# A change to a kernel

A Trainium2 kernel in Tile. Each change is traced through the code before it is run; then its result is given, and at the end why.

## The inputs

From the reference program:

~~~python
D_MODEL = 1024
BATCH = 1
SEQ = 2048
DEPTH = 1
GRID_W = 64
CTX_LEN = 256
D_MIX = D_MODEL
RET_DIM = 64
RET_WIDTH = D_MIX // 2
RET_HEADS = RET_WIDTH // RET_DIM
RWKV_DIM = 64
RWKV_WIDTH = D_MIX - RET_WIDTH
RWKV_HEADS = RWKV_WIDTH // RWKV_DIM
DECAY_LORA = 64
ICLR_LORA = 64
GATE_LORA = 128
CHUNK = 128
CONV_W = 3
N_EXPERTS = 16
EC_CAPACITY = 2
D_EXPERT = D_MODEL
ROPE_BASE = 10000.0
NORM_EPS = 1e-6
RWKV_GN_EPS = 64e-5
RET_COLS = 5 * RET_WIDTH
RWKV_SPLITS = (RWKV_WIDTH, RWKV_WIDTH, RWKV_WIDTH, DECAY_LORA, DECAY_LORA, ICLR_LORA, GATE_LORA, GATE_LORA)
RWKV_COLS = sum(RWKV_SPLITS)
D_IN = RET_COLS + RWKV_COLS
kernel_name = 'hybrid_retention_rwkv7_ecmoe_dit_layer'
_drawn_inputs = setup_inputs
def setup_inputs(seed: int = 0) -> dict:
    key = jax.random.key(seed)
    ks = jax.random.split(key, 24)
    nrm = lambda k, shape, s: s * jax.random.normal(k, shape, jnp.float32)
    L, D, W, E, F = DEPTH, D_MODEL, RWKV_WIDTH, N_EXPERTS, D_EXPERT
    return {
        'x': nrm(ks[0], (BATCH, SEQ, D), 1.0),
        'c': nrm(ks[1], (BATCH, D), 1.0),
        'ctx': nrm(ks[2], (BATCH, CTX_LEN, D), 1.0),
        'c_ctx': nrm(ks[3], (D,), 1.0),
        'w_mod': nrm(ks[4], (L, D, 6 * D), 0.5 * D ** -0.5),
        'b_mod': nrm(ks[5], (L, 6 * D), 0.02),
        'norm_gains': 1.0 + nrm(ks[6], (L, 4, D), 0.1),
        'w_in': nrm(ks[7], (L, D, D_IN), D ** -0.5),
        'rwkv_conv': jnp.array([0.3, 1.0, 0.3], jnp.float32)[None, :, None] + nrm(ks[8], (L, CONV_W, RWKV_COLS), 0.05),
        'rwkv_w0': jnp.linspace(-6.0, -1.0, W, dtype=jnp.float32) + nrm(ks[9], (L, 2, W), 0.1),
        'rwkv_w2': nrm(ks[10], (L, 2, DECAY_LORA, W), 0.5 * DECAY_LORA ** -0.5),
        'rwkv_a0': nrm(ks[11], (L, W), 0.1),
        'rwkv_a2': nrm(ks[12], (L, ICLR_LORA, W), 0.5 * ICLR_LORA ** -0.5),
        'rwkv_g2': nrm(ks[13], (L, 2, GATE_LORA, W), GATE_LORA ** -0.5),
        'rwkv_k_k': 0.85 + nrm(ks[14], (L, W), 0.05),
        'rwkv_k_a': 1.0 + nrm(ks[15], (L, W), 0.05),
        'rwkv_r_k': nrm(ks[16], (L, W), 0.1),
        'rwkv_lnx_w': 1.0 + nrm(ks[17], (L, W), 0.1),
        'rwkv_lnx_b': nrm(ks[18], (L, W), 0.02),
        'w_out': nrm(ks[19], (L, D_MIX, D), D_MIX ** -0.5),
        'w_router': nrm(ks[20], (L, D, E), D ** -0.5),
        'w_gate': nrm(ks[21], (L, E, D, F), D ** -0.5),
        'w_up': nrm(ks[22], (L, E, D, F), D ** -0.5),
        'w_down': nrm(ks[23], (L, E, F, D), F ** -0.5),
    }
def setup_inputs(seed=0):
    import zlib
    import numpy as np
    out = dict(_drawn_inputs(seed))
    spreads = {}
    factors = {'rwkv_lnx_b': 6.423}
    for name, (base, spread) in spreads.items():
        noise = np.random.default_rng([zlib.crc32(name.encode()), seed]).standard_normal(out[name].shape)
        drawn = base * np.exp(spread * noise) if base else spread * noise
        out[name] = __import__('jax').numpy.asarray(drawn.astype(out[name].dtype))
    for name, factor in factors.items():
        out[name] = (out[name] * factor).astype(out[name].dtype)
    return out
~~~

## The kernel

This version passes the check below. Parts that the changes do not touch are left out, as marked.

~~~python
from contextlib import ExitStack
import numpy as np
import concourse.bass as bass
import concourse.tile as tile
from concourse import mybir
from concourse._compat import with_exitstack
F32 = mybir.dt.float32
F32R = mybir.dt.float32r
BF16 = mybir.dt.bfloat16
I32 = mybir.dt.int32
AF = mybir.ActivationFunctionType
OP = mybir.AluOpType
# ... lines 13 to 18 left out
W = 512
KT = 8
# ... lines 21 to 60 left out
    same = p[:, None] // 8 == p[None, :] // 8
# ... lines 62 to 68 left out
def body(ctx: ExitStack, tc, a, out, scratch, stop=None, only=None):
# ... lines 70 to 85 left out
    g.bk = scratch("s_bk", [4, 128, NTOK // 128, 4, 64])
# ... lines 87 to 92 left out
    g.rb = scratch("s_rb", [T // 128, 128, 256])
# ... lines 94 to 106 left out
    vec, act, pool = Ordered(nc.vector), Ordered(nc.scalar), Ordered(nc.gpsimd)
# ... lines 108 to 110 left out
    def columns_phase():
        with ExitStack() as es:
# ... lines 113 to 123 left out
            u.s1 = s1 = one.tile([128, KT, 2], F32, name="s1")
# ... lines 125 to 163 left out
            def turned(tiles, n, k, turn=turn):
                pt = pps.tile([128, 512], F32, name="ht", bufs=2)
                for i, xt in enumerate(tiles):
# ... lines 167 to 182 left out
            def merged(segs):
                r = []
                for s, t0, n in segs:
                    if r and r[-1][0] == s and r[-1][1] + r[-1][2] == t0:
                        r[-1] = (s, r[-1][1], r[-1][2] + n)
                    else:
                        r.append((s, t0, n))
# ... lines 190 to 195 left out
            def edges(segs, hi, lo):
                c0 = 0
                for s, t0, n in merged(segs):
                    for tok, col in ((t0 - 1, c0), (t0 + n, c0 + 1 + n)):
                        for i, dst in enumerate((hi, lo)):
# ... lines 201 to 206 left out
            def store(s, t0, m, c, hi, lo):
                for j in range(0, m, 128):
                    n_ = ((T if s else 0) + t0 + j) // 128
                    for i, x in enumerate((hi, lo)):
                        nc.gpsimd.dma_start(out=g.hT[n_, :, i], in_=x[:, :, c + j:c + j + 128])
            def prepare(segs, hi, lo):
# ... lines 213 to 220 left out
                for i, (s, t0, m, c) in enumerate(todo):
# ... lines 222 to 234 left out
            for j, (s, t0, m, c) in enumerate(steps(PARTS[0])):
                if j < WM:
                    wm.append(pool.tile([128, KT, 256], F32, name="wm", bufs=WM))
# ... lines 238 to 254 left out
            for j in range(8):
                if j >= WM:
                    wm.append(pool.tile([128, KT, 256], F32, name="wm", bufs=WM))
# ... lines 258 to 281 left out
            nc.vector.tensor_add(sh1, pv[:, 0:8], bb[:, 0:8, None].to_broadcast([128, 8, 2]))
            nc.vector.tensor_add(s1, pv[:, 8:16], bb[:, 8:16, None].to_broadcast([128, 8, 2]))
            nc.vector.tensor_scalar(s1, s1, 1.0, None, op0=OP.add)
            nc.vector.tensor_mul(s1, s1, prm[:, P_G:P_G + 8, None].to_broadcast([128, 8, 2]))
# ... lines 286 to 291 left out
            nc.vector.tensor_mul(hf, ph, s1[:, :, 0:1].to_broadcast([128, KT, 4]))
            nc.vector.tensor_add(hf, hf, sh1[:, :, 0:1].to_broadcast([128, KT, 4]))
# ... lines 294 to 309 left out
            for i, segs in enumerate(PARTS):
                pieces, c0 = [], 0
                for j, (s, t0, n) in enumerate(segs):
                    if j and len(merged(segs)) > 1:
                        c0 += 2
                    pieces.append((s, t0, n, c0))
# ... lines 316 to 353 left out
    def u_cols(u, hi, lo, pieces, prep, rows, hooks):
# ... lines 355 to 379 left out
        def conv(w, wc, m, pi, prow, dst):
            h, l = w
            s, t0, n, c0 = pieces[pi]
            for o in range(0, n, 256):
                ps = pps.tile([128, 258], F32, name="pu", bufs=3)
                cs_ = slice(c0 + o, c0 + o + 258)
                for k in range(KT):
                    for j, (x, y) in enumerate(((h, hi), (l, hi), (h, lo))):
# ... lines 388 to 398 left out
        def later(cost, step):
            queue.append((clock[0] + 1, cost, step))
# ... lines 401 to 420 left out
        def rates(wt, pi, tp):
# ... lines 422 to 434 left out
            for hp in range(4):
                for d, dst in enumerate((g.sf, g.sb)):
# ... lines 437 to 473 left out
        def column(wt, j, nm, hp, pi):
# ... lines 475 to 498 left out
            def turned():
# ... lines 500 to 503 left out
                nc.vector.tensor_add(bt[:, :n // 128], ps[:, :n // 128],
                                     lnb[:, None, hcols].to_broadcast([128, n // 128, 128]))
# ... lines 506 to 522 left out
                    bks[hp] = tp.tile([128, 6, 4, 64], F32, name="bk")
# ... lines 524 to 531 left out
    WM = 3
    U_BUDGET = 1.5
    halves = lambda x: x.rearrange("p (m z t) -> p m z t", z=2, t=64)
    def k_piece(u, k, ic, bk, hp, c, n, tp, pps, later):
        sq = tp.tile([128, 512], F32, name="sq", bufs=2)
        nc.scalar.activation(sq[:, :n], k, AF.Square, scale=prm[:, P_KK + hp:P_KK + hp + 1])
        def norms():
# ... lines 539 to 547 left out
            nc.vector.tensor_copy(rs.rearrange("p m (h e) -> p m h e", e=HD)[:, :m], rn[:, :m, :, None].to_broadcast([128, m, 2, HD]))
# ... lines 549 to 567 left out
    def early_loads():
# ... lines 569 to 571 left out
        first.cum, first.bk = box[:, 0:1024], box[:, 1024:3072]
# ... lines 573 to 586 left out
        nc.vector.memset(start.rearrange("p (n t) -> p n t", t=C)[:, :, 0:1], 0.0)
        first.e = box[:, 5056:6096]
        first.w = [box[:, 6096 + 16 * i:6112 + 16 * i].rearrange("p (s c) -> p s c", c=4) for i in range(3)]
    def early_decays():
        ar = first.ring[:, 0].rearrange("p (z t) -> p z t", z=2)
        decays(nc.vector, nc.scalar, 0, first.cum, ar, first.w[0], True)
        decays_b(nc.vector, first.bk.rearrange("p (n o t) -> p n o t", o=4, t=C), first.cum)
    v16 = lambda x: x.rearrange("p (n t) -> p n t", t=C)
# ... lines 595 to 609 left out
    def decays_b(vec, bk, cum):
        v4 = lambda x: x.rearrange("p (n z t) -> p n z t", z=2, t=C)
# ... lines 612 to 615 left out
    C = 64
# ... lines 617 to 620 left out
    if not only:
        columns_phase()
    elif only == "s":
        early_loads()
        early_decays()
    if stop == "u":
        hold.close()
        return
    g.y = scratch("s_y", [2, T, W])
    SLOTS = 12
    RAWS = 3
    def rwkv():
        with ExitStack() as es:
            one = es.enter_context(tc.tile_pool(name="s1", bufs=1, reuse_waits="tile"))
            pps = es.enter_context(tc.tile_pool(name="sp", bufs=1, space=PSUM, reuse_waits="tile"))
            sc = first.scan
            masks = [sc[:, 0:128], sc[:, 128:256]]
            half = sc[:, 384:386]
            Y = [one.tile([128, 16, C], F32, name=f"y{d}") for d in range(2)]
            Dn = one.tile([128, 16, 32], F32, name="D")
            pc = pps.tile([128, 3, 2, 4, C], F32, name="pC", bufs=1)
            held = ExitStack()
            turn_ = [0]
            def stage():
                turn_[0] += 1
                return first.stage[(turn_[0] + 3) % 7]
            ready, columns = ret_columns(es, held)
            Z = [None, None]
            H = [slice(0, 64), slice(64, 128)]
            hc = lambda h: slice(64 * h, 64 * h + 64)
            v16 = lambda x: x.rearrange("p (n t) -> p n t", t=C)
            END = object()
            ended = []
            def fill(n):
                for i in range(n):
                    step = next(columns, END)
                    if step is END:
                        ended.append(True)
                        break
                    if step:
                        return n - i - 1
                return 0
            class Job:
                def __init__(self, n, d, col, rows, store, is_ctx, last):
                    self.n = n
                    self.d, self.col, self.rows, self.store, self.ctx, self.last = d, col, rows, store, is_ctx, last
                    self.rev = (lambda x: x[:, ::-1]) if d else (lambda x: x)
                    self.o2 = (1, 0) if d else (0, 1)
                def loads(self):
                    d, col = self.d, self.col
                    def load(src, x):
                        nc.sync.dma_start(out=x.rearrange("p (h t) -> p h t", h=4),
                                          in_=src[:, :, col:col + NB].rearrange("h p t -> p h t"))
                    self.cum, self.ar = first.cum, first.ring[:, self.n % 3].rearrange("p (z t) -> p z t", z=2)
                    if self.n:
                        load((g.sf, g.sb)[d], self.cum)
                        load(g.nkk, self.ar[:, 0])
                    if not self.ctx:
                        load(g.r, self.ar[:, 1])
                def loads_b(self):
                    col = self.col
                    if not self.n:
                        self.bk = first.bk.rearrange("p (n o t) -> p n o t", o=4, t=C)
                        return
                    self.bk = one.tile([128, 8, 4, C], F32, name="bk")
                    nc.sync.dma_start(out=self.bk.rearrange("p (h m) o t -> p h (m o t)", m=2),
                                      in_=g.bk[:, :, col // 128:col // 128 + 2].rearrange("h p m o t -> p h (m o t)"))
                def decays(self):
                    self.e, self.w = first.e, first.w[self.n % 3]
                    if self.n:
                        decays(vec, act, self.d, self.cum, self.ar, self.w, self.ctx)
                    self.r = self.ar[:, 1].rearrange("p (s c t) -> p s c t", c=4, t=C)
                    self.av = self.ar.rearrange("p z (s c t) -> p s c z t", c=4, t=C)
                def decays_b(self):
                    if self.n:
                        decays_b(vec, self.bk, self.cum)
                    self.bkv = self.bk.rearrange("p (s m) (q y) t -> p s m q (y t)", m=2, q=2)
                    self.ab = one.tile([128, 2, 2, 8, C], F32, name="ab")
                    self.rb = {}
                def product(self, m, q):
# ... lines 701 to 707 stand in the diff
                            mm(ps[hh][:, s, 0:64 * nz], self.bkv[H[hh], s, m, q, :],
                               self.av[H[hh], s, 2 * m + q, 0:nz, :], start=True, stop=True)
                    for z in range(nz):
                        for hh in range(2):
                            o = self.rb[m, q][:, hh:8:2, :] if z else self.ab[:, q, m, hh:8:2, :]
# ... lines 713 to 719 stand in the diff
                        vec.transpose(out=self.xp[r], in_=self.rev(src)[:, :, None, :].to_broadcast([32, 32, 2, 16]))
                def inverses(self, j0, j1):
                    if j0 == 31:
                        self.dm = one.tile([128, 512], F32, name="dm")
                        nc.gpsimd.memset(self.dm, 0.0)
                        for z in range(2):
                            nc.gpsimd.tensor_copy(self.dm[:, 16 * z:496 + 16 * z:33], half[:, z:z + 1].to_broadcast([128, 16]))
                    dm = self.dm.rearrange("p (s r) -> p s r", r=16)
                    ma = self.xp.rearrange("p (t j) -> p t j", j=32)
                    ma = ma[:, :, ::-1] if self.d else ma
                    for j in range(j0, j1, -1):
# ... lines 731 to 738 stand in the diff
                    for b in (1 - d, d):
                        r, t = slice(64 * q + 32 * b, 64 * q + 32 * b + 32), slice(32 * b, 32 * b + 32)
                        o = y[r, :, t].rearrange("p u t -> p t u")
                        vec.transpose(out=self.rev(o), in_=dm[r, :, ::-1] if d else dm[r])
                    vec.transpose(out=Dn[r].rearrange("p u c -> p (u c)"), in_=y[r, :, t])
                def values(self):
                    self.uv = one.tile([128, 2, 2, W], F32, name="uv", bufs=2)
                    for q in range(2):
                        for m in range(2):
                            c = 2 * m + q
                            nc.sync.dma_start(out=self.uv[64 * (1 - q):64 * (1 - q) + 64, q, m, :],
                                              in_=self.rows[64 * c:64 * c + 64, :])
                    self.bkt = {}
                def copies_a(self):
                    self.at = one.tile([128, 2, 4, 128], F32, name="at")
                    for m in range(2):
                        ps = pps.tile([128, 4, 128], F32, name="pD", bufs=2)
                        for s in range(4):
                            turn(ps[:, s, :], self.av[:, s, 2 * m:2 * m + 2, 0, :], ident)
                        act.copy(out=self.at[:, m], in_=ps)
                def copies_b(self, m, q):
                    t = self.bkt[m, q] = stage().rearrange("p (s t) -> p s t", s=4)
                    ps = pps.tile([128, 4, 128], F32, name="pD", bufs=2)
                    for s in range(4):
                        turn(ps[:, s, :], self.bkv[:, s, m, q, :], ident)
                    act.copy(out=t, in_=ps)
                def solve(self):
                    ab, uv = self.ab, self.uv
                    def unit(fn, m):
                        ps = pps.tile([128, 8, C], F32, name="pD", bufs=2)
                        for h in range(8):
                            for q in range(2):
                                fn(ps[H[q], h, :], q, h)
                        return ps
                    f0, y = {}, Y[self.d]
                    for m in range(2):
                        ps = unit(lambda o, q, h: mm(o, ab[H[1 - q], q, m, h, :], uv[H[1 - q], q, m, hc(h)],
                                                     start=True, stop=True), m)
                        f0[m] = one.tile([128, 8, C], F32, name="f0", bufs=2)
                        act.copy(out=f0[m], in_=ps)
                        yield
                    er, lr = ([slice(64 * q + 32 * b, 64 * q + 32 * b + 32) for q in range(2)] for b in (self.d, 1 - self.d))
                    lt = slice(32 - 32 * self.d, 64 - 32 * self.d)
                    qt = one.tile([128, 16, 32], F32, name="qt")
                    ps = pps.tile([128, 16, 32], F32, name="pD", bufs=2)
                    for u in range(16):
                        for q in range(2):
                            mm(ps[lr[q], u, :], ab[er[q], q, u // 8, u % 8, lt], Dn[er[q], u, :], start=True, stop=True)
                    for q in range(2):
                        act.copy(out=qt[lr[q]], in_=ps[lr[q]])
                    yield
                    ps = pps.tile([128, 16, 32], F32, name="pD", bufs=2)
                    for u in range(16):
                        for q in range(2):
                            mm(ps[er[q], u, :], qt[lr[q], u, :], y[lr[q], u, lt], start=True, stop=True)
                    for q in range(2):
                        act.copy(out=y[er[q], :, lt], in_=ps[er[q]])
                    yield
                    for m in range(2):
                        ps = unit(lambda o, q, h: mm(o, y[H[q], 8 * m + h, :], f0[m][H[q], h, :], start=True, stop=True), m)
                        for q in range(2):
                            act.copy(out=uv[H[q], q, m, :], in_=ps[H[q]].rearrange("p h t -> p (h t)"))
                        yield
                    self.pt = {}
                    for m in self.o2:
                        self.pt[m] = one.tile([128, 2, 4, C], F32, name="ptt", bufs=3)
                        for q in range(2):
                            ps = pps.tile([128, 4, 128], F32, name="pD", bufs=2)[:, :, 0:C]
                            for s in range(4):
                                for hh in range(2):
                                    mm(ps[H[hh], s, :], self.at[H[q], m, s, 64 * hh:64 * hh + 64],
                                       y[H[q], 8 * m + 2 * s + hh, :], start=True, stop=True)
                            act.copy(out=self.pt[m][:, q], in_=ps)
                        yield
                def chain(self):
                    d, uv = self.d, self.uv
                    by_hh = lambda x: x.rearrange("p (s h t) -> p h s t", h=2, t=C)
                    pus, pys, pz = (pc[:, 0, 0], pc[:, 1, 0]), (pc[:, 1, 1], pc[:, 2, 0]), pc[:, 0, 1]
                    for m in self.o2:
                        for q in self.o2:
                            c = 2 * m + q
                            z = Z[d]
                            if z is not None:
                                for h in range(8):
                                    s, hh = h // 2, h % 2
                                    mm(pus[hh][H[q], s, :], self.pt[m][H[hh], q, s, :], z[H[hh], s, :],
                                       start=True, stop=True)
                                for hh in range(2):
                                    x = by_hh(uv[H[q], q, m, :])[:, hh]
                                    vec.tensor_add(x, pus[hh][H[q]], x)
                            yield
                            if not (self.last and c == (0 if d else 3)):
                                for h in range(8):
                                    s, hh = h // 2, h % 2
                                    mm(pz[H[hh], s, :], self.bkt[m, q][:, s, 64 * hh:64 * hh + 64],
                                       uv[:, q, m, hc(h)], start=True, stop=True)
                                zn = one.tile([128, 4, C], F32, name=f"z{d}", bufs=2)
                                wb = self.w[:, :, c:c + 1].to_broadcast([128, 4, C])
                                if z is None:
                                    vec.tensor_mul(zn, pz, wb)
                                else:
                                    vec.tensor_add(zn, pz, z)
                                    vec.tensor_mul(zn, zn, wb)
                                Z[d] = zn
                            yield
                            if not self.ctx:
                                for h in range(8):
                                    s, hh = h // 2, h % 2
                                    o = pys[hh][H[q], s, :]
                                    mm(o, self.r[H[hh], s, c, :], z[H[hh], s, :], start=True, stop=False)
                                    mm(o, self.rb[m, q][:, h, :], uv[:, q, m, hc(h)], start=False, stop=True)
                                if q == self.o2[1]:
                                    yo = one.tile([128, W], F32, name="yo", bufs=2)
                                    for hh in range(2):
                                        act.copy(out=by_hh(yo)[:, hh], in_=pys[hh])
                                    (act if self.last else nc.sync).dma_start(out=self.store[128 * m:128 * m + 128, :], in_=yo)
                            yield
            jobs = []
            for i in range(9):
                for d in range(2):
                    if i == 0:
                        t0, col = T, T
                        y0 = None
                    else:
                        t0 = col = NB * (8 - i) if d else NB * (i - 1)
                        y0 = g.y[d, t0:t0 + NB, :]
                    jobs.append(Job(len(jobs), d, col, g.v[t0:t0 + NB, :], y0, i == 0, i == 8))
            def ahead(job):
                r = {i: [] for i in range(20)}
                r[0].append(job.loads)
                r[AT_LOAD] += [job.loads_b, job.decays]
                r[AT_DEC].append(job.decays_b)
                for i, (m, q) in enumerate((m, q) for q in job.o2 for m in job.o2):
                    r[AT_PROD + i].append(lambda m=m, q=q: job.product(m, q))
                for i, q in enumerate(job.o2):
                    r[AT_DIAG[i]].append(lambda q=q: job.corners(q))
                for i in range(len(INV) - 1):
                    r[AT_INV + i].append(lambda i=i: job.inverses(INV[i], INV[i + 1]))
                for q in range(2):
                    r[AT_SPREAD + q].append(lambda q=q: job.spread(q))
                return r
            rate = [0.0]
            def fill_slot(x):
                rate[0] += x
                n = int(rate[0])
                rate[0] += fill(n) - n
            side = ahead(jobs[0])
            jobs[0].loads()
            jobs[0].loads_b()
            ready()
            jobs[0].decays()
            jobs[0].decays_b()
            for y in Y:
                pool.memset(y, 0.0)
            for i in range(AT_PROD, SLOTS):
                for f in side.get(i, []):
                    f()
                fill(F_FIRST[i - AT_PROD])
            chain = iter(())
            for j, job in enumerate(jobs):
                nxt = ahead(jobs[j + 1]) if j + 1 < len(jobs) else {}
                job.values()
                solve = job.solve()
                for i in range(SLOTS):
                    next(chain, None)
                    if i == AT_COPY:
                        job.copies_a()
                    fill_slot(F_SLOT * F_BEAT[(SLOTS * j + i) % len(F_BEAT)])
                    for _ in range(SOLVE.count(i)):
                        next(solve)
                    if 1 <= i <= 2:
                        for q in job.o2:
                            job.copies_b(job.o2[i - 1], q)
                    for f in side.get(SLOTS + i, []) + nxt.get(i, []):
                        f()
                side = nxt
                chain = job.chain()
            weight = None
            places = [first.ring[:, (len(jobs) + i) % 3, 512 * j:512 * j + 512] for j in range(4) for i in range(2)]
            def spare():
                places.append(places.pop(0))
                return places[-1]
            for _ in chain:
                fill(F_END)
                if ended and not weight:
                    held.close()
                    weight = out_weights(spare)
                for _ in range(4 if weight else 0):
                    next(weight, None)
            if not weight:
                for _ in columns:
                    pass
                held.close()
                weight = out_weights(spare)
            for _ in weight:
                pass
    def out_weights(stage):
        pool = later.enter_context(tc.tile_pool(name="ow", bufs=1, side="right", reuse_waits="tile"))
        g.wh, g.wl = (pool.tile([128, KT, D], F32R, name=n) for n in ("woh", "wol"))
        wo = a["w_out"].rearrange("l (k p) n -> p (l k) n", p=128)
        for k in range(KT):
            for j in range(2):
                js = slice(512 * j, 512 * j + 512)
                raw = stage()
                nc.sync.dma_start(out=raw, in_=wo[:, k, js])
# ... lines 944 to 952 stand in the diff
        wp = held.enter_context(tc.tile_pool(name="rw", bufs=KT, side="right", reuse_waits="tile"))
        pool = held.enter_context(tc.tile_pool(name="rp", bufs=2, side="right", reuse_waits="tile"))
        pps = es.enter_context(tc.tile_pool(name="rps", bufs=1, space=PSUM, reuse_waits="tile"))
        wv = w_in.rearrange("(k p) n -> p k n", p=128)
        rs = pool.tile([128, 20], F32, name="rs", bufs=1)
        nc.sync.dma_start(out=rs, in_=a["c_ret_small"])
        kdec = rs[:, 0:16].rearrange("p (d h) -> p d h", d=2)
        cdec = rs[:, 16:20, None].to_broadcast([128, 4, HD])
        H = [slice(0, 64), slice(64, 128)]
        hc = lambda h: slice(64 * h, 64 * h + 64)
        h8 = lambda x: x.rearrange("p (h e) -> p h e", e=HD)
        def decayed(k):
            kx = pool.tile([128, W], F32, name="rt", bufs=1)
            for d, x in enumerate((kx, k)):
                nc.gpsimd.tensor_mul(h8(x), h8(k), kdec[:, d, :, None].to_broadcast([128, 8, HD]))
            return kx
        def states(i, kx, k, v, S):
            ps = pps.tile([128, 2, 4, HD], F32, name="pr", bufs=1)
            for d in range(2):
                for h in range(8):
                    mm(ps[H[h % 2], d, h // 2, :], (kx, k)[d][:, hc(h)], v[:, hc(h)], start=True, stop=True)
            f = pool.tile([128, W], F32, name="ru")[:, 0:256]
            act.copy(out=f.rearrange("p (s e) -> p s e", e=HD), in_=ps[:, 0])
            nc.sync.dma_start(out=g.kvf[i], in_=f)
            n = pool.tile([128, 4, HD], F32, name="rsb")
            if S is None:
                vec.tensor_copy(n, ps[:, 1])
            else:
                nc.gpsimd.tensor_mul(n, S, cdec)
                vec.tensor_add(n, n, ps[:, 1])
            if 1 <= i <= 16:
                nc.sync.dma_start(out=g.rb[i - 1], in_=n.rearrange("p s e -> p (s e)"))
            return n
        def raw_weights(j, k, raw):
            nc.sync.dma_start(out=raw, in_=wv[:, k, W * j:W * j + W])
            return raw
        def weights(raw):
            hi, lo = wp.tile([128, W], F32R, name="rwh"), wp.tile([128, W], F32R, name="rwl")
            act.copy(out=hi, in_=raw)
            vec.tensor_sub(lo, raw, hi.bitcast(F32))
            return hi, lo
        def fetch(j, kind, i):
            h = pool.tile([128, 2, KT, 128], F32R, name="rh")
            nc.gpsimd.dma_start(out=h, in_=g.hT[i])
            rope = None
            if kind in "qk" and i < 16:
                rope = pool.tile([128, 128], F32, name="rope")
                nc.sync.dma_start(out=rope, in_=a["c_rope"][:, i, :])
            return h, rope
        todo = [(j, kind, i) for j, kind in enumerate("qkvgg") for i in range(17 if kind in "kv" else 15, -1, -1)]
        head = []
        def ready():
            head.append(fetch(*todo[0]))
        def columns():
            ahead = head[0]
            w = [weights(raw) for raw in first.raw]
            nxt, raws, back = [], [], None
            for n, (j, kind, i) in enumerate(todo):
                if nxt:
                    w, nxt = nxt, []
                h, rope = ahead
                if kind == "v":
                    kt = pool.tile([128, W], F32, name="rkt", bufs=1)
                    nc.sync.dma_start(out=kt, in_=g.ret[128 * i:128 * i + 128, W:2 * W])
                ps = pps.tile([128, W], F32, name="pr", bufs=1)
                for k in range(KT):
                    for z, (x, y) in enumerate(((0, 0), (0, 1), (1, 0))):
                        mm(ps, h[:, x, k, :], w[k][y], start=(k == 0 and z == 0), stop=(k == KT - 1 and z == 2))
                        if k < KT - 1 or z < 2:
                            yield
                    if k == 0 and n + 1 < len(todo):
                        ahead = fetch(*todo[n + 1])
                    if len(w) < KT:
                        w.append(weights(raws.pop(0)))
                    if i == 0 and j < 4 and k:
                        nxt.append(weights(raws.pop(0)))
                    lead = k if i == 0 else k - 8 if i == 1 else -9
                    if j < 4 and 0 <= lead + RAWS < KT:
                        raws.append(raw_weights(j + 1, lead + RAWS, pool.tile([128, W], F32, name="rwr", bufs=RAWS)))
                    if kind == "v" and k == 3:
# ... lines 1033 to 1035 left out
                if rope is not None:
# ... lines 1037 to 1039 left out
                    for z in range(2):
                        vec.tensor_mul(t4[:, :, z, :], u4[:, :, 1 - z, :],
                                       rope[:, None, 64 + 32 * z:96 + 32 * z].to_broadcast([128, 8, 32]))
                    vec.tensor_mul(h8(u), h8(u), rope[:, None, 0:64].to_broadcast([128, 8, HD]))
# ... lines 1044 to 1061 left out
    def out_phase():
        with ExitStack() as es:
            one = es.enter_context(tc.tile_pool(name="o1", bufs=1, reuse_waits="tile"))
            two = es.enter_context(tc.tile_pool(name="o2", bufs=2, reuse_waits="tile"))
# ... lines 1066 to 1073 left out
            cdec = cd[:, :, None].to_broadcast([128, 4, HD])
# ... lines 1075 to 1082 left out
            def gain_rows():
                nc.sync.dma_start(out=wr, in_=a["w_router"].rearrange("l (k p) e -> p (l k) e", p=128))
                for i, (name, src) in enumerate((("gt", g.mod[0:1, :]), ("sh2", g.mod[1:2, :]), ("sc2", g.mod[2:3, :]))):
# ... lines 1086 to 1102 left out
            def head_norm(x, ss, n, eps):
                rstd(ss, 1.0 / HD, eps)
                vec.tensor_mul(heads(x), heads(x), ss[:, :, None].to_broadcast([128, n, HD]))
# ... lines 1106 to 1115 left out
            class Chunk:
                def __init__(self, i):
                    self.i, self.r = i, slice(128 * i, 128 * i + 128)
                def turns(self):
# ... lines 1120 to 1122 left out
                    for j, n in enumerate(("qT", "kT")):
# ... lines 1124 to 1128 left out
                        self.T.append(t)
                def scores(self):
                    qT, kT = self.T
                    self.qds = two.tile([128, 2, 4, 128], F32, name="qds")
                    pool.tensor_mul(self.qds.rearrange("p d s t -> p d (s t)"),
                                         qT.rearrange("p s t -> p (s t)")[:, None, :].to_broadcast([128, 2, 512]), qd)
                    self.sm = []
                    for hh in range(2):
# ... lines 1137 to 1139 left out
                        self.sm.append(one.tile([128, 2, 4, 128], F32, name="sm", bufs=4))
                        vec.tensor_mul(self.sm[hh], ps[:, None].to_broadcast([128, 2, 4, 128]), rm[:, :, hh])
                def loads(self):
# ... lines 1143 to 1146 left out
                    nc.sync.dma_start(out=Sb.rearrange("p s e -> p (s e)"), in_=g.rb[self.i])
# ... lines 1148 to 1157 left out
                    py = pps.tile([128, 2, 512], F32, name="py", bufs=1)
# ... lines 1159 to 1179 left out
                def gates(self):
# ... lines 1181 to 1184 left out
                    pool.tensor_mul(gs, gs, lnw[:, None, :].to_broadcast([128, 2, W]))
# ... lines 1186 to 1207 left out
                def mix(self):
                    self.pm = []
                    for j in range(2):
                        pm = pps.tile([128, 512], F32, name="pm", bufs=3)
                        self.pm.append(pm)
                        for n, k in enumerate(ORDER):
                            for z, (x, w) in enumerate(((self.lh, wh), (self.lh, wl), (self.ll, wh))):
# ... lines 1215 to 1217 left out
                def mixed(self):
# ... lines 1219 to 1222 left out
                    for j, pm in enumerate(self.pm):
# ... lines 1224 to 1227 left out
                    for j, pm in enumerate(self.pm):
                        js = slice(512 * j, 512 * j + 512)
                        vec.scalar_tensor_tensor(self.t[:, js], pm, ss[:, 0:1], rows["gt"][:, js], op0=OP.mult, op1=OP.mult)
                def norms(self):
                    x, t = self.x, self.t
                    vec.tensor_add(x, x, t)
                    nc.sync.dma_start(out=g.acc[self.r, :].rearrange("p (a b) -> p a b", b=256),
                                      in_=zero[:, None, :].to_broadcast([128, 4, 256]))
# ... lines 1236 to 1325 left out
    def moe_phase():
        with ExitStack() as es:
# ... lines 1328 to 1330 left out
            slots = keep.tile([128, CAP], BF16, name="slots")
            take = weights(es)
            with tc.tile_pool(name="tk", bufs=1) as one, tc.tile_pool(name="tkp", bufs=1, space=PSUM) as pps:
# ... lines 1334 to 1338 left out
                b16 = lambda x: x[:, :, None].to_broadcast([128, NT, E_])
# ... lines 1340 to 1360 left out
                nc.vector.tensor_copy(aux[:, :, :, 0], part[:, :, None].to_broadcast([128, E_, NT]))
# ... lines 1362 to 1370 left out
                for bit in range(28, -1, -2):
                    tr = one.tile([128, 3], I32, name="trial", bufs=2)
                    nc.vector.tensor_tensor(tr, bits, thr.to_broadcast([128, 3]), op=OP.bitwise_or)
# ... lines 1374 to 1444 left out
    def experts(es, aux, pos, slots, first, take):
# ... lines 1446 to 1468 left out
        def choose(st, e, oh, j):
# ... lines 1470 to 1476 left out
            st.x.append(gather(g.h2, idx, "xr"))
# ... lines 1478 to 1480 left out
            st.idx.append(idx)
            st.gate.append(gate)
# ... lines 1483 to 1490 left out
        def passes(ps, x, y, first, last):
            for z, (p, q) in enumerate(((x[0], y[0]), (x[0], y[1]), (x[1], y[0]))):
# ... lines 1493 to 1504 left out
        def whole(more):
# ... lines 1506 to 1508 left out
            for r, y, x in loaded:
                normed(y, x, nc.gpsimd)
                normal.append((r, y))
            loaded.clear()
            if more and left:
# ... lines 1514 to 1518 left out
                loaded.append((r, y, x))
# ... lines 1520 to 1614 left out
~~~

## The check

Each version is built for the chip and then run in the instruction-level simulator with its race detector on. The run must end, and the outputs must be finite and agree with the reference within bounds. A version can fail by a data race, a semaphore race, a deadlock, NaN or inf, wrong values, a read of memory that it has not written, or a refusal by the build. The simulator fills memory that was never written with NaN and refuses most reads of bytes that still belong to an earlier tile. Tile gives a tile its slot at its first write; tiles of one tag take their slots in the order in which the code first writes them, while other ready work may be reordered; a deadlock over slots is found when the kernel is built.

## Change 1, to the kernel above

~~~diff
--- before.py
+++ after.py
@@ -701,7 +701,7 @@
                     mask = masks[self.d]
                     nz = 1 if self.ctx else 2
                     if not self.ctx:
-                        self.rb[m, q] = one.tile([128, 8, C], F32, name="rb", bufs=10)
+                        self.rb[m, q] = one.tile([128, 8, C], F32, name="rb", bufs=9)
                     ps = [pps.tile([128, 4, 128], F32, name="pA", bufs=2) for _ in range(2)]
                     for s in range(4):
                         for hh in range(2):
@@ -713,7 +713,8 @@
                             vec.tensor_mul(o, ps[hh][:, :, 64 * z:64 * z + 64],
                                                  mask[:, None, 64 * z:64 * z + 64].to_broadcast([128, 4, 64]))
                 def corners(self, q):
-                    self.xp = self.e[:, 0:1024]
+                    if q == self.o2[0]:
+                        self.xp = one.tile([128, 1024], F32, name="xp")
                     for b in range(2):
                         r = slice(64 * q + 32 * b, 64 * q + 32 * b + 32)
                         src = self.ab[r, q].rearrange("p m h (y t) -> p y t (m h)", y=2)[:, b]
@@ -731,8 +732,9 @@
                         n = 16 - j // 2
                         sh = [128, j, n]
                         tv = one.tile([128, 144], F32, name="dtmp")[:, 0:j * n].rearrange("p (s r) -> p s r", r=n)
-                        nc.gpsimd.tensor_mul(tv, ma[:, j, 0:j, None].to_broadcast(sh), dm[:, j:j + 1, j // 2:].to_broadcast(sh))
-                        nc.gpsimd.tensor_add(dm[:, 0:j, j // 2:], dm[:, 0:j, j // 2:], tv)
+                        eng = nc.gpsimd if j > J_VEC else vec
+                        eng.tensor_mul(tv, ma[:, j, 0:j, None].to_broadcast(sh), dm[:, j:j + 1, j // 2:].to_broadcast(sh))
+                        eng.tensor_add(dm[:, 0:j, j // 2:], dm[:, 0:j, j // 2:], tv)
                 def spread(self, q):
                     d, y = self.d, Y[self.d]
                     dm = self.dm.rearrange("p (s r) -> p r s", r=16)
@@ -944,9 +946,10 @@
                 act.copy(out=g.wh[:, k, js], in_=raw)
                 nc.gpsimd.tensor_sub(g.wl[:, k, js], raw, g.wh[:, k, js].bitcast(F32))
                 yield
-    AT_LOAD, AT_DEC, AT_PROD, AT_DIAG, AT_INV, AT_SPREAD, AT_COPY = 2, 3, 4, (6, 8), 8, 14, 5
+    AT_LOAD, AT_DEC, AT_PROD, AT_DIAG, AT_INV, AT_SPREAD, AT_COPY = 2, 3, 4, (6, 8), 8, 16, 5
     INV = (31, 26, 21, 16, 11, 6, 0)
-    SOLVE = (2, 3, 4, 5, 6, 7, 8, 9)
+    SOLVE = (2, 3, 6, 7, 8, 9, 10, 11)
+    J_VEC = 11
     F_FIRST = (0, 0, 3, 6, 6, 6, 24, 24)
     F_SLOT, F_END, F_BEAT = 8.9, 8, (1, 1)
     def ret_columns(es, held):
~~~

### Trace

1. The hunks in order:
 - `product`: tag `rb` goes from 10 to 9 slots of 2048 bytes.
 - `corners`: `self.xp` leaves `first.e` for a new tile, tag `xp`, pool `one` (bufs=1), 4096 bytes.
 - `inverses`: GpSimd for `j > J_VEC`, `vec` otherwise, on `dtmp` and `dm`.
 - Constants: `AT_SPREAD` 14 to 16; `SOLVE` from (2..9) to (2, 3, 6, 7, 8, 9, 10, 11); new `J_VEC = 11`.

2. `rb`. A job that is not a context job writes four tiles, at slots 4, 5, 6 and 7 of the iteration before its own. Its chain runs one iteration after its own, and reads them in the segments of slots 2, 5, 8 and 11 (three yields per chunk). Take job j+2 writing in iteration j+1. At slot 7, job j still holds two (slots 8 and 11 to come), job j+1 holds four, and job j+2 holds three and wants a fourth. That is ten, which agrees with the old constant.
 With nine, the `vec.tensor_mul` at slot 7 waits for the chain's matmul at slot 8. Does that matmul need a later Vector instruction? It reads `z`, made in slot 4, and `uv`, added to by `vec` in slot 6; both precede. `next(chain, None)` is the first thing in slot 8, and the product's own matmuls write PSUM `pA`, not `rb`, so they do not wait on the `rb` slot. Only a stall results here.

3. `xp`. It is made at `q == self.o2[0]`, which is the first corner called (slot 6); the second (slot 8) fills the other 64 partitions. Each call writes two 32-row blocks of 1024 values, so all 128 rows are written before `inverses`, which is appended after `corners` in slot 8. Last read is piece 13, slot 1 of the job's own iteration; the next job writes `xp` in slot 6. One slot suffices.

4. `inverses` on `vec`. Operands `tv`, `ma` and `dm` are fp32 SBUF tiles over all 128 partitions, so every start quadrant is equal, and both operations are legal on Vector. `J_VEC` is a local of `body` set beside `INV`, read only when a job runs. The switch from GpSimd to Vector inside one `dm` is a tracked dependency between tiles. No fault shows.

5. Space: minus 2048 for `rb`, plus 4096 for `xp`, so 2 KiB more per partition. The total cannot be formed, since many tiles are left out.

6. The new schedule. `ahead` has keys 0 to 19, so 16 and 17 exist. `side.get(SLOTS + i, [])` puts `spread(0)` in slot 4 and `spread(1)` in slot 5 of the job's own iteration. `solve` has eight yields: two for `f0`, one for `qt`, one for `y`, two for `uv`, two for `pt`. `SOLVE` has eight entries. `f0` runs in slots 2 and 3, `qt` in slot 6, `pt` in slots 10 and 11. `Dn` and `Y` are written in 4 and 5 and read from 6, so the step order inside one job holds. `copies_a` at slot 5 precedes `pt`. `dm` is read by `spread` in slots 4 and 5, and the next job's `dm` starts in slot 8: clear.

7. Which other tiles does the later `qt` keep alive? It reads `ab`: `mm(ps[lr[q], u, :], ab[er[q], q, u // 8, u % 8, lt], Dn[er[q], u, :], ...)`. `ab` is `one.tile([128, 2, 2, 8, C], F32, name="ab")`, with no `bufs`, in a pool of `bufs=1`: one slot. The next job makes its `ab` in `decays_b` (slot 3) and first writes it in `product` at slot `AT_PROD = 4`.
 Before the change, `qt` ran in slot 4 inside the `SOLVE` loop, ahead of `side.get(...) + nxt.get(i, [])` in the same slot. The last read of the old `ab` was therefore just ahead of the first write of the new one.
 Now job j's `qt` is traced in slot 6, and job j+1's products write `ab` in slots 4 and 5 ahead of it.

8. Iteration 0 by hand, with jobs 0 and 1.
 - Slot 2 and 3: `f0` matmuls read ab(0).
 - Slot 4: `spread(0)` of job 0, then `product` of job 1: `vec.tensor_mul(o, ps[hh]..., mask...)` into `self.ab`. As a context job it has `nz = 1`, so all its multiplies go to ab(1). ab(1) takes its slot at this write, and must wait until every accessor of ab(0) is done, `qt` included.
 - Slot 5: `spread(1)` of job 0: `vec.transpose(out=Dn[r]...)` for rows 64 and up.
 - Slot 6: `qt` matmuls read ab(0) and `Dn[er[q]]` for both `q`.

9. Is there a way round? The multiply of slot 4 waits for `qt`. `qt` waits for the `Dn` rows of `spread(1)`. `spread(1)` is on `vec`, and `vec` is `Ordered(nc.vector)`, so by its name it is kept in code order: behind the slot 4 multiply. That closes a cycle.
 The body of `Ordered` is left out. If it did not hold the order, the scheduler could pull `spread(1)` and `qt` forward. `pA` adds a second loop if the `mm` calls keep order: two `pA` slots are taken by slot 4's product, so slot 5's product matmuls wait for that multiply and would stand in front of `qt`. The body of `mm` is not shown.

10. Could it show as something else? Tile makes a release depend on all accessors of a tile, so the new write is held back and does not overwrite ab(0); neither wrong values nor a race follows. `solve` also binds `ab = self.ab` of its own job, so no name is mixed up.

11. Weighing. The `rb` cut stalls but resolves; `xp`, `dm`, `Dn` and the engine switch hold. The two-slot move of `qt` past the next job's first write of the single-slot `ab` is met in the first iteration, on each schedule that keeps Vector in code order. The forecast is a cycle over the slot of `ab`, expected to be found when the kernel is built.

Verdict before the run: it deadlocks (chance of passing: 7 in 100).

### Result

The version deadlocked.

~~~text
DeadlockException: Deadlock detected!
Tile dm_8373 (needed by I-8374, InstMemset from kernel.py::725) is waiting for a slot of tag 'dm' (without tag= or offset=, a tile's tag is its name) of pool 's1' (bufs=1); all of that tag's slots are held by dm_7862.
Tile bk_8684 (needed by I-8685, InstDMACopy from kernel.py::686) is waiting for a slot of tag 'bk' (without tag= or offset=, a tile's tag is its name) of pool 's1' (bufs=1); all of that tag's slots are held by bk_8106.
Tile uv_9197 (needed by I-9198, InstDMACopy from kernel.py::751) is waiting for a slot of tag 'uv' (without tag= or offset=, a tile's tag is its name) of pool 's1' (bufs=2); all of that tag's slots are held by uv_7986, uv_8550.
Tile rwr_9871 (needed by I-9872, InstDMACopy from kernel.py::990) is waiting for a slot of tag 'rwr' (without tag= or offset=, a tile's tag is its name) of pool 'rp' (bufs=3); all of that tag's slots are held by rwr_9758, rwr_9763, rwr_9804.
Tile rope_8223 (needed by I-8224, InstDMACopy from kernel.py::1003) is waiting for a slot of tag 'rope' (without tag= or offset=, a tile's tag is its name) of pool 'rp' (bufs=2); all of that tag's slots are held by rope_7997, rope_8121.
Tile ab_8152 (needed by I-8175, InstTensorTensor from kernel.py::100) is waiting for a slot of tag 'ab' (without tag= or offset=, a tile's tag is its name) of pool 's1' (bufs=1); all of that tag's slots are held by ab_7760.
Tile pA_8205 (needed by I-8207, InstMatmult from kernel.py::100) is waiting for a slot of tag 'pA' (without tag= or offset=, a tile's tag is its name) of pool 'sp' (bufs=2); all of that tag's slots are held by pA_8165, pA_8166.
Tile rh_8396 (needed by I-8397, InstDMACopy from kernel.py::999) is waiting for a slot of tag 'rh' (without tag= or offset=, a tile's tag is its name) of pool 'rp' (bufs=2); all of that tag's slots are held by rh_8119, rh_8221.
If the tiles on a line above must be live at the same time, raise bufs= for their tag or give some of them another tag.
[cut]
~~~

## Trying a fix

Steps 7 to 9 found it: `ab_8152`, needed by I-8175, waits behind `ab_7760`, and `pA_8205` behind `pA_8165` and `pA_8166`. The repair must put `product` after `qt`; shifting its dependents too avoids a second 8192-byte `ab`. The message is cut.

~~~diff
--- before.py
+++ after.py
@@ -947,5 +947,5 @@
                 nc.gpsimd.tensor_sub(g.wl[:, k, js], raw, g.wh[:, k, js].bitcast(F32))
                 yield
-    AT_LOAD, AT_DEC, AT_PROD, AT_DIAG, AT_INV, AT_SPREAD, AT_COPY = 2, 3, 4, (6, 8), 8, 16, 5
+    AT_LOAD, AT_DEC, AT_PROD, AT_DIAG, AT_INV, AT_SPREAD, AT_COPY = 2, 3, 6, (8, 10), 10, 16, 5
     INV = (31, 26, 21, 16, 11, 6, 0)
     SOLVE = (2, 3, 6, 7, 8, 9, 10, 11)
~~~

In slot 6 `qt` now precedes the next write of `ab`. Corners follow their products; inverses occupy 10 to 15, before `spread` at 16 and 17. `xp` and `dm` remain disjoint between jobs. At slot 9, `rb` needs one, four and four tiles: exactly nine. The patch adds no space, but the shortened first fill remains untested. A pass is likely. Chance of passing: 85 in 100.

The patched version passed the check.

The run confirms that products from slot 6 on, behind `qt`, remove the cycle, and that the extra 2 KiB and the shorter first fill pass (not run on a chip). The patch cures the fault for the check. It gives up the two slots that the change left between the last inverse piece and `spread`, and the last two entries of `F_FIRST` go unused. The try's "must" is too strong: a second `ab` slot would also let the slot 4 multiply go ahead of `qt`. It was not run, and whether it fits was not shown.

## Why change 1 failed

The deciding rule is that a tag's new tile waits while all its slots are held, so the last read of a single-slot tile has to be able to finish without work queued behind the next tile's first write. The message gives the rule and the code supplies the order. Before the change, the spreads ran in slots 2 and 3, and `qt` ran in slot 4 ahead of that slot's `product` call.

On a chip. The build stops while the instructions are being ordered, so no program exists and nothing reaches a chip.

The trace in hindsight. Step 7 decided it, step 8 placed it in iteration 0, and the run of change 1 bears both out.

Step 9 rested on the unprinted bodies of `Ordered` and `mm`. The message gives kernel.py::100 for both the multiply and the matmul, so both likely pass through one ordering helper, and the `pA` line agrees with the second loop.

Step 2's count of ten `rb` tiles holds for products in slots 4 to 7. Whether nine would only stall there was not shown, because the build stopped first. In the patched version the fourth product runs in slot 9, after the chain's read in slot 8, so nine are enough.

The patched version passed with the new `xp` tile and the engine switch of `J_VEC = 11`, so the space that step 5 left open suffices and step 4's view of the switch stands for the check.

To carry over. When a step of a software pipeline is moved, find, for each single-slot tag that it touches, the last use of a tile and the first write of the next tile. If that use now comes after that write in the code, check whether it, or anything it needs, sits behind that write on an in-order engine, directly or through another wait. If nothing does, and the use does not otherwise depend on that write or on work that waits for it, the write only waits.
